# A change to a kernel

A Trainium2 kernel in raw Bass. Each change is traced through the code before it is run; then its result is given, and at the end why.

## The inputs

From the reference program:

~~~python
D_MODEL = 1024
BATCH = 1
SEQ = 1024
DEPTH = 1
CHUNK = 64
EPS = 1e-6
SSD_HEADS = 16
SSD_HEAD_DIM = 64
SSD_INNER = SSD_HEADS * SSD_HEAD_DIM
SSD_GROUPS = 4
SSD_HPG = SSD_HEADS // SSD_GROUPS
SSD_STATE = 128
SSD_CONV = 4
SSD_CONV_CH = SSD_INNER + 2 * SSD_GROUPS * SSD_STATE
HG_HEADS = 8
HG_KDIM = 128
HG_VDIM = 128
HG_K = HG_HEADS * HG_KDIM
HG_V = HG_HEADS * HG_VDIM
MIX_WIDTH = SSD_INNER + HG_V
IN_SIZES = (SSD_INNER, SSD_CONV_CH, SSD_HEADS, HG_K, HG_K, HG_V, HG_V)
IN_COLS = SSD_INNER + SSD_CONV_CH + SSD_HEADS + 2 * HG_K + 2 * HG_V
PEER_HEADS = 8
PEER_KEYS = 128
PEER_EXPERTS = PEER_KEYS * PEER_KEYS
PEER_TOPK = 16
PEER_QDIM = 256
PEER_HALF = PEER_QDIM // 2
PEER_BLOCK = 128
kernel_name = "hymba_ssd_hgrn2_peer_block"
_drawn_inputs = setup_inputs
def setup_inputs(seed: int = 0) -> dict:
    key = jax.random.key(seed)
    ks = jax.random.split(key, 20)
    f32 = jnp.float32
    nrm = lambda k, shape, sc: jax.random.normal(k, shape, f32) * sc
    dt0 = jnp.exp(jax.random.uniform(ks[4], (DEPTH, SSD_HEADS), f32, np.log(1e-3), np.log(1e-1)))
    return {
        "x": nrm(ks[0], (BATCH, SEQ, D_MODEL), 1.0),
        "ln_mix_w": 1.0 + nrm(ks[1], (DEPTH, D_MODEL), 0.05),
        "w_in": nrm(ks[2], (DEPTH, D_MODEL, IN_COLS), D_MODEL ** -0.5),
        "conv_w": nrm(ks[3], (DEPTH, SSD_CONV, SSD_CONV_CH), SSD_CONV ** -0.5),
        "conv_b": nrm(ks[5], (DEPTH, SSD_CONV_CH), 0.02),
        "dt_bias": dt0 + jnp.log(-jnp.expm1(-dt0)),
        "a_log": jnp.log(jax.random.uniform(ks[6], (DEPTH, SSD_HEADS), f32, 1.0, 16.0)),
        "d_skip": 1.0 + nrm(ks[7], (DEPTH, SSD_HEADS), 0.1),
        "ssd_norm_w": 1.0 + nrm(ks[8], (DEPTH, SSD_INNER), 0.05),
        "lb_logits": 1.0 + nrm(ks[9], (DEPTH + 1, HG_K), 0.1),
        "hg_norm_w": 1.0 + nrm(ks[10], (DEPTH, HG_V), 0.05),
        "w_out": nrm(ks[11], (DEPTH, MIX_WIDTH, D_MODEL), MIX_WIDTH ** -0.5),
        "ln_ffn_w": 1.0 + nrm(ks[12], (DEPTH, D_MODEL), 0.05),
        "w_query": nrm(ks[13], (DEPTH, D_MODEL, PEER_HEADS * PEER_QDIM), D_MODEL ** -0.5),
        "sub_keys": nrm(ks[14], (DEPTH, PEER_HEADS, 2, PEER_KEYS, PEER_HALF), PEER_HALF ** -0.5),
        "u_table": nrm(ks[15], (DEPTH, PEER_EXPERTS, D_MODEL), D_MODEL ** -0.5),
        "v_table": nrm(ks[16], (DEPTH, PEER_EXPERTS, D_MODEL), 0.5),
        "ln_final_w": 1.0 + nrm(ks[17], (D_MODEL,), 0.05),
    }
def setup_inputs(seed=0):
    import zlib
    import numpy as np
    out = dict(_drawn_inputs(seed))
    spreads = {}
    factors = {'lb_logits': 4.035}
    for name, (base, spread) in spreads.items():
        noise = np.random.default_rng([zlib.crc32(name.encode()), seed]).standard_normal(out[name].shape)
        drawn = base * np.exp(spread * noise) if base else spread * noise
        out[name] = __import__('jax').numpy.asarray(drawn.astype(out[name].dtype))
    for name, factor in factors.items():
        out[name] = (out[name] * factor).astype(out[name].dtype)
    return out
~~~

## The kernel

This version passes the check below. Parts that the changes do not touch are left out, as marked.

~~~python
from contextlib import ExitStack
import concourse.bass as bass
from concourse import mybir
ALU = mybir.AluOpType
ACT = mybir.ActivationFunctionType
AX = mybir.AxisListType
F32 = mybir.dt.float32
U32 = mybir.dt.uint32
P = 128
SEQ, D = 1024, 1024
NB = SEQ // P
KT = D // P
EPS = 1e-6
HALF, HC = SEQ // 2, NB // 2
GROUPS, HPG, HD = 4, 4, 64
XW = HPG * HD
# ... lines 17 to 23 left out
HEADS = 8
HG_COLS = 4 * P
HG_PARTS = [slice(0, P), slice(P, 2 * P), slice(2 * P, HG_COLS)]
HG_PIECES = 2 + NB // 2
HEAD_PARTS = [[0], [1], [2, 3], [4, 5]]
LEVELS = 7
MIX = 2 * D
# ... lines 31 to 36 left out
DB = NB // 2
# ... lines 38 to 40 left out
GE = 8
NG = KEYS // GE
SLOTS = 2 * GE
UT = 3
# ... lines 45 to 47 left out
RING = 5
OB = 3
SELB = 64
MB = DB - 1
PAIR = 2 * DB * P
LOW = -3.0e38
def cols(c):
    return slice(c * P, (c + 1) * P)
# ... lines 56 to 73 left out
def past(count):
    return count + 1
# ... lines 76 to 103 left out
        right = m[:, :, 1, :]
# ... lines 105 to 114 left out
def input_norm(nc, x, ln_w, w_ssd, C, hnT, w_group, group_in):
    with ExitStack() as ctx:
        def sb(name, shape, dt=F32):
            return ctx.enter_context(nc.sbuf_tensor("nrm_" + name, shape, dt))
# ... lines 119 to 127 left out
        ss = sb("ss", [P, NB])
        rs = sb("rs", [P, NB])
        lnw = sb("lnw", [P, KT])
        BANKS = 4
        ps = ctx.enter_context(nc.psum_tensor("nrm_ps", [P, BANKS, 512], F32))
# ... lines 133 to 204 left out
        def sb(name, shape, dt=F32):
            return ctx.enter_context(nc.sbuf_tensor("head_" + name, shape, dt))
# ... lines 207 to 219 left out
        self.gs = [sb("gs0", [P, HC, P])]
        self.gend = sb("gend", [P, NB])
        self.G, self.k, self.q, self.ke, self.qs = [[flat[:, i * HALF:(i + 1) * HALF]] for i in range(5)]
        self.W = [flat[:, 5 * HALF:(5 + LEVELS) * HALF].rearrange("p (j l) -> p j l", j=LEVELS)]
# ... lines 224 to 227 left out
        self.q_ready, self.v_ready, self.g_ready = sem("q_ready"), sem("v_ready"), sem("g_ready")
        self.span, self.decayed, self.weighted = sem("span"), sem("decayed"), sem("weighted")
        self.own_prep = sem("own_prep")
    def second(self, nc, ctx):
        def sb(name, shape):
            return ctx.enter_context(nc.sbuf_tensor("head_" + name, shape, F32))
# ... lines 234 to 239 left out
def heads_act(nc, act, H, n, half, part, raw):
    raw_q, raw_f, raw_g = raw
    G, W = H.G[half], H.W[half]
# ... lines 243 to 248 left out
    elif part in (1, 2):
# ... lines 250 to 258 left out
def heads_dve(nc, dve, prep, H, u, half, part, reset, raw_v):
    n = u * 2 + half
    G, W, k, q, ke, qs = H.G[half], H.W[half], H.k[half], H.q[half], H.ke[half], H.qs[half]
# ... lines 262 to 301 left out
def ssd(nc, w, w_in, w_ssd, par, w_hg, lb_logits, C, hnT, Y, spent, hw, H):
    with ExitStack() as ctx:
        def sb(name, shape, dt=F32):
            return ctx.enter_context(nc.sbuf_tensor("ssd_" + name, shape, dt))
# ... lines 306 to 311 left out
        def psum(name, shape):
            return ctx.enter_context(nc.psum_tensor("ssd_" + name, shape, F32))
# ... lines 314 to 328 left out
        awide = sb("awide", [P, HPG, P])
        natural = sb("natural", [P, 3 * P])
        dec = sb("dec", [P, HPG, P])
        att = sb("att", [P, HPG, P])
# ... lines 333 to 336 left out
        state = sb("state", [P, HPG, HD])
        ps_piece = psum("ps_piece", [P, 2, 512])
        ps_cb = psum("ps_cb", [P, 512])
        ps_turn = psum("ps_turn", [P, 512])
        ps_rows = psum("ps_rows", [P, HPG, P])
        ps_y = psum("ps_y", [P, 2, HPG, HD])
        ps_state = psum("ps_state", [P, 512])
# ... lines 344 to 346 left out
        piece_made, piece_out = sem("piece_made"), sem("piece_out")
# ... lines 348 to 353 left out
        stage_a, natural_out = sem("stage_a"), sem("natural_out")
        diff_ready, dec_ready, att_ready = sem("diff_ready"), sem("dec_ready"), sem("att_ready")
        stage_b, chunk_done, state_ready = sem("stage_b"), sem("chunk_done"), sem("state_ready")
# ... lines 357 to 363 left out
        def _(sp):
# ... lines 365 to 372 left out
            with sp.Fori(1, GROUPS) as u:
                for i, part in enumerate(SSD_PARTS):
                    sp.wait_ge(piece_made, past(u * 2 * SSD_PIECES - (SSD_PIECES - 2 * i - 1 if i < CT else 0)))
                    sp.dma_start(w[:, :, part], w_ssd[bass.ds(u, 1), :, :, part].rearrange("o p k c -> p (o k) c")
# ... lines 377 to 381 left out
        def _(pool):
            nc.gpsimd.memset(raw[:, 0, :, 0:PAD], 0.0).then_inc(padded, 1)
            with pool.Fori(0, GROUPS) as u:
                for c in range(NB):
                    if c % HC == 0:
# ... lines 387 to 393 stand in the diff
            def piece(u, half, p):
                if half == 0 and (p % 2 == 0 or p == 1):
                    pe.wait_ge(w_in[p // 2 if p % 2 == 0 else CT], (u + 1) * 16)
                n = (u * 2 + half) * SSD_PIECES + p
                if not (isinstance(n, int) and n < 2):
                    pe.wait_ge(piece_out, past(n - 1))
                bank = ps_piece[:, p % 2, :]
                for k in range(KT):
                    if p % 2 == 0:
                        i = p // 2
                        mm = nc.tensor.matmul(bank, w[:, k, i * P:(i + 1) * P],
                                              hnT[:, half, k, :],
                                              start=(k == 0), stop=(k == KT - 1))
                    else:
                        mm = nc.tensor.matmul(bank[:, 0:XW + HPG], hnT[:, half, k, cols(p // 2)],
                                              w[:, k, CT * P:SSD_COLS], start=(k == 0), stop=(k == KT - 1))
                mm.then_inc(piece_made, 1)
            def head_piece(half, p):
                pe.wait_ge(head_in, 16 * KT)
                pe.wait_ge(piece_out, past(GROUPS * 2 * SSD_PIECES + half * HG_PIECES + p - 1))
                bank = ps_piece[:, p % 2, :]
                for kt in range(KT):
                    wk = first_weights(Y, kt)
                    if p < 2:
                        mm = nc.tensor.matmul(bank, wk[:, p * P:(p + 1) * P], hnT[:, half, kt, :],
                                              start=(kt == 0), stop=(kt == KT - 1))
                    else:
                        mm = nc.tensor.matmul(bank[:, 0:2 * P], hnT[:, half, kt, cols(p - 2)],
                                              wk[:, 2 * P:4 * P], start=(kt == 0), stop=(kt == KT - 1))
                mm.then_inc(piece_made, 1)
            def sums(n, half):
# ... lines 425 to 428 left out
                nc.tensor.matmul(ps_sum[:, 0:m], C["tri"][:], av, start=True, stop=True)
                nc.tensor.matmul(ps_sum[:, m:2 * m], C["ones"][:], av, start=True, stop=True).then_inc(summed, 1)
            def body(u, last):
                for c in range(NB):
                    half = c // HC
                    if c % HC == 0:
                        pe.wait_ge(activated, past((u * 2 + half + 1) * CT))
                    pe.wait_ge(wide_ready, past(u * NB + c + 1))
                    pe.wait_ge(att_ready, past(u * NB + c))
# ... lines 438 to 446 stand in the diff
                    else:
                        for p in HEAD_PARTS[c % HC]:
                            head_piece(half, p)
                    if c % HC == HC - 2 and not (last and half == 1):
                        sums(u * 2 + half + 1, 1 - half)
                    pe.wait_ge(state_ready, past(u * NB + c + 1))
                    pe.wait_ge(chunk_done, past(u * NB + c))
                    pe.wait_ge(att_ready, past(u * NB + c + 1))
                    nc.tensor.matmul(ps_y[:, 0].rearrange("p r d -> p (r d)"), xc[:, 3, cols(c)],
                                     state[:].rearrange("p r d -> p (r d)"), start=True, stop=True)
                    for r in range(HPG):
                        nc.tensor.matmul(ps_y[:, 1, r, :], att[:, r, :], xdt[:, r, :], start=True, stop=True)
                    nc.tensor.matmul(ps_state[:, 0:XW], natural[:, 2 * P:3 * P],
                                     xdte[:].rearrange("p r d -> p (r d)"), start=True, stop=True).then_inc(stage_b, 1)
            for half in range(2):
                for p in range(SSD_PIECES):
                    piece(0, half, p)
# ... lines 464 to 466 left out
        def _(act):
# ... lines 468 to 470 left out
            def out(u, half, p):
# ... lines 472 to 475 left out
                if p % 2 == 0:
                    nc.scalar.activation(raw[:, half, p // 2, PAD:PAD + HALF], ps_piece[:, p % 2, :],
                                         ACT.Copy).then_inc(piece_out, 1)
                else:
                    nc.scalar.activation(rawz[:, half * HC + p // 2, :], ps_piece[:, p % 2, 0:XW + HPG],
                                         ACT.Copy).then_inc(piece_out, 1)
            def head_out(half, p):
                act.wait_ge(piece_made, past(GROUPS * 2 * SSD_PIECES + half * HG_PIECES + p + 1))
                bank = ps_piece[:, p % 2, 0:HALF if p < 2 else 2 * P]
                nc.scalar.activation(first_piece(Y, half, p), bank, ACT.Copy).then_inc(piece_out, 1)
# ... lines 486 to 505 left out
            def body(u, last):
                for c in range(NB):
                    half = c // HC
                    act.wait_ge(stage_a, past(u * NB + c + 1))
                    act.wait_ge(chunk_done, past(u * NB + c))
                    nc.scalar.activation(natural[:], ps_turn[:, 0:3 * P], ACT.Copy).then_inc(natural_out, 1)
# ... lines 512 to 541 left out
        def _(dve):
# ... lines 543 to 601 left out
            def body(u, last):
                pu = pr[:, bass.ds(u, 1), :].rearrange("p o c -> p (o c)")
                for c in range(NB):
# ... lines 605 to 608 left out
                    if c == 0:
                        dve.wait_ge(stage_b, past(u * NB))
                        nc.vector.memset(state[:], 0.0).then_inc(state_ready, 1)
                    def wide(ap):
                        return ap[:, c, :].unsqueeze(2).to_broadcast([P, HPG, HD])
                    dve.wait_ge(stage_a, past(u * NB + c + 1))
                    dve.wait_ge(stage_b, past(u * NB + c))
# ... lines 616 to 627 left out
                    nc.vector.tensor_tensor(att[:], dec[:], ps_cb[:, 0:P].unsqueeze(1).to_broadcast([P, HPG, P]),
                                            ALU.mult).then_inc(att_ready, 1)
                    if not (last and half == 1):
                        prepare(u + half, 1 - half, c % HC)
                    else:
                        if c % HC == 0:
# ... lines 634 to 637 left out
                            dve.wait_ge(piece_out, past(GROUPS * 2 * SSD_PIECES + HG_PIECES))
                        heads_dve(nc, dve, head_prep, H, 0, 0, c % HC, C["reset"][:, 0:HALF], first_raw(Y, 0)[3])
                    dve.wait_ge(stage_b, past(u * NB + c + 1))
                    own.done(nc.vector.tensor_tensor(state[:], state[:], wide(decay_all), ALU.mult))
                    ins = nc.vector.tensor_tensor(state[:], state[:],
                                                  ps_state[:, 0:XW].rearrange("p (r d) -> p r d", r=HPG), ALU.add)
                    own.done(ins)
                    if c < NB - 1:
                        dve.sem_inc(state_ready, 1)
                    own.done(nc.vector.tensor_tensor(y[:], ps_y[:, 0], wide(from_start), ALU.mult))
                    own.done(nc.vector.tensor_tensor(y[:], y[:], ps_y[:, 1], ALU.add))
                    own.done(nc.vector.tensor_tensor(y[:], y[:], skip[:], ALU.add))
                    own.done(nc.vector.tensor_tensor(
                        Y[:, c, bass.ds(u * XW, XW)], y[:].rearrange("p r d -> p (r d)"), zs[:, c, :], ALU.mult))
# ... lines 652 to 658 left out
def hgrn(nc, w_hg, C, hnT, Y, osq, ysq, sel, sel_zeroed, H):
    with ExitStack() as ctx:
        def sb(name, shape, dt=F32):
            return ctx.enter_context(nc.sbuf_tensor("hg_" + name, shape, dt))
# ... lines 663 to 668 left out
        def psum(name, shape):
            return ctx.enter_context(nc.psum_tensor("hg_" + name, shape, F32))
        H.second(nc, ctx)
        w = H.w
        raw_q = sb("raw_q", [P, SEQ])
        raw_f = sb("raw_f", [P, SEQ])
        raw_vg = sb("raw_vg", [P, NB, 2 * P])
        junk = sb("junk", [P, P])
# ... lines 677 to 683 stand in the diff
        ps_att = psum("ps_att", [P, LEVELS + 1, P])
        ps_turn = psum("ps_turn", [P, 512])
        ps_o = psum("ps_o", [P, 512])
        ps_state = psum("ps_state", [P, 512])
        piece_made, piece_out = sem("piece_made"), sem("piece_out")
        stage_a, stage_b, mask_done = sem("stage_a"), sem("stage_b"), sem("mask_done")
        ken_ready, att_ready, state_ready = sem("ken_ready"), sem("att_ready"), sem("state_ready")
        o_squared, o_gated, kept = sem("o_squared"), sem("o_gated"), sem("kept")
# ... lines 692 to 697 stand in the diff
            with eng.Fori(0, HEADS - 1) as u:
                body(u, False)
            body(HEADS - 1, True)
        @block.sync
        def _(sp):
            prime(sp, primed)
            with sp.Fori(2, HEADS) as u:
                for i, part in enumerate(HG_PARTS):
                    sp.wait_ge(piece_made, past(u * 2 * HG_PIECES - (HG_PIECES - i - 1 if i < 2 else 0)))
                    sp.dma_start(w[:, :, part], w_hg[bass.ds(u, 1), :, :, part].rearrange("o p k c -> p (o k) c")
# ... lines 708 to 713 left out
        def _(pe):
            def piece(u, half, p):
                if half == 0 and p <= 2:
                    pe.wait_ge(H.w_in[p], u * 16)
                n = (u * 2 + half) * HG_PIECES + p
                pe.wait_ge(piece_out, past(n - 1))
                bank = ps_piece[:, p % 2, :]
                for kt in range(KT):
                    if p < 2:
                        mm = nc.tensor.matmul(bank, w[:, kt, p * P:(p + 1) * P],
                                              hnT[:, half, kt, :],
                                              start=(kt == 0), stop=(kt == KT - 1))
                    else:
# ... lines 727 to 757 stand in the diff
        def _(act):
            def first_out(half, p):
                place = (raw_q, raw_f)[p][:, half * HALF:(half + 1) * HALF] if p < 2 else raw_vg[:, half * HC + p - 2, :]
                nc.scalar.activation(place, first_piece(Y, half, p), ACT.Copy).then_inc(piece_out, 1)
            def out(u, half, p):
                n = u * 2 + half
                act.wait_ge(piece_made, past(n * HG_PIECES + p + 1))
                if p < 2:
                    nc.scalar.activation((raw_q, raw_f)[p][:, half * HALF:(half + 1) * HALF], ps_piece[:, p % 2, :],
                                         ACT.Copy).then_inc(piece_out, 1)
                else:
                    if p == 2:
                        act.wait_ge(H.v_ready, past(n - 1))
                    nc.scalar.activation(raw_vg[:, half * HC + p - 2, :], ps_piece[:, p % 2, 0:2 * P],
                                         ACT.Copy).then_inc(piece_out, 1)
            def prepare(n, half, part):
                if part == 3:
                    return
                if part == 0:
# ... lines 777 to 804 stand in the diff
                act.dma_start(sel[:, pairs, 0:P // SELB].rearrange("a i q two t -> a i (q two t)"),
                              zero[:].unsqueeze(1).to_broadcast([P, KEYS // 4, 2 * P])).then_inc(sel_zeroed, 16)
            act.sem_inc(piece_out, HG_PIECES)
            for p in range(HG_PIECES):
# ... lines 809 to 811 left out
        def _(dve):
            prep = Own(dve, H.own_prep, 1)
            nc.vector.memset(masked[:], 0.0).then_inc(cleared, 1)
            dve.wait_ge(cleared, past(1))
            def prepare(u, half, part):
                if part == 0:
# ... lines 818 to 853 stand in the diff
            heads(dve, body)
            dve.wait_ge(kept, past(HEADS))
def need(eng, sem, count):
    if count > 0:
        eng.wait_ge(sem, count)
class Route:
    def __init__(self, nc, ctx):
        def sb(name, shape, dt=F32):
            return ctx.enter_context(nc.sbuf_tensor("route_" + name, shape, dt))
        def sem(name):
            return ctx.enter_context(nc.semaphore("route_" + name))
        self.ut = sb("ut", [P, 2, KT, P])
        self.wk = sb("wk", [P, WK])
        self.xg = sb("xg", [P, KT, 2 * P])
        self.qs = sb("qs", [P, 2, 2 * P])
# ... lines 869 to 882 left out
        flat = self.ut[:].rearrange("p s k c -> p (s k c)")
# ... lines 884 to 960 left out
def mix_out(nc, x, w_out, mix_w, ffn_w, w_route, sel, sel_zeroed, C, Y, osq, ysq, xnT, R):
    with ExitStack() as ctx:
        def sb(name, shape, dt=F32):
            return ctx.enter_context(nc.sbuf_tensor("mo_" + name, shape, dt))
# ... lines 965 to 970 left out
        def psum(name, shape):
            return ctx.enter_context(nc.psum_tensor("mo_" + name, shape, F32))
# ... lines 973 to 976 left out
        ss = sb("ss", [P, NB])
# ... lines 978 to 1057 left out
                        mm = nc.tensor.transpose(bank[:, j, :], Y[:, b, k * P:(k + 1) * P], C["ident"][:])
# ... lines 1059 to 1065 left out
                    mm = nc.tensor.transpose(ps_x[:, j, :], Y[:, b, D + k * P:D + (k + 1) * P], C["ident"][:])
# ... lines 1067 to 1129 left out
        def _(act):
# ... lines 1131 to 1159 left out
            for b in range(NB):
# ... lines 1161 to 1181 left out
                nc.scalar.activation(Y[:, b, D:MIX], Y[:, b, 0:D], ACT.Square,
                                     accum_out=ss[:, b:b + 1]).then_inc(h_squared, 1)
# ... lines 1184 to 1223 left out
        def _(dve):
# ... lines 1225 to 1262 left out
            for b in range(NB):
# ... lines 1264 to 1266 left out
                nc.vector.tensor_tensor(Y[:, b, 0:D], ps_h[:].rearrange("p a c -> p (a c)"), xr,
                                        ALU.add).then_inc(h_ready, 1)
# ... lines 1269 to 1273 left out
                nc.vector.tensor_scalar(ss[:, b:b + 1], ss[:, b:b + 1], 1.0 / D, EPS, ALU.mult,
                                        ALU.add).then_inc(h_meaned, 1)
# ... lines 1276 to 1280 left out
                nc.vector.scalar_tensor_tensor(out=Y[:, b, D:MIX], in0=Y[:, b, 0:D], scalar=rs[:, b:b + 1], in1=fw,
# ... lines 1282 to 1286 left out
def peer(nc, w_route, u_cols, v_cols, u_rows, v_rows, fin_w, sel, C, Y, hnT, R, out):
    with ExitStack() as ctx:
        def sb(name, shape, dt=F32):
            return ctx.enter_context(nc.sbuf_tensor("peer_" + name, shape, dt))
        def sem(name):
            return ctx.enter_context(nc.semaphore("peer_" + name))
        def psum(name, shape):
            return ctx.enter_context(nc.psum_tensor("peer_" + name, shape, F32))
        ur = sb("ur", [P, RING, D])
        vr = sb("vr", [P, RING, D])
        va = sb("va", [P, GE, D // 2])
# ... lines 1298 to 1300 left out
        first_key = sb("first_key", [P, MB * P], U32)
# ... lines 1302 to 1309 left out
        ps_q = psum("ps_q", [P, 2, 2 * P])
        ps_s = psum("ps_s", [P, 2, 2, KEYS])
        ps_t = psum("ps_t", [P, 4, P])
        ps_d = psum("ps_d", [P, 2, 512])
        ps_o = psum("ps_o", [P, OB, 512])
        xT = hnT[:, 0]
        vb = hnT[:, 1]
        ut, wk, qs, xg, picks = [R.ut[:, 0], R.ut[:, 1], ut2[:]], R.wk, R.qs, R.xg, R.picks
        fw = wk[:, 0:D]
        mflat = mt[:].rearrange("p s c -> p (s c)")
        hot_a = [mflat[:, i * 512:(i + 1) * 512].rearrange("p (q c) -> p q c", q=4) for i in range(2)]
        hot_b = [mflat[:, 1024 + i * 512:1024 + (i + 1) * 512].rearrange("p (q c) -> p q c", q=4) for i in range(2)]
# ... lines 1322 to 1328 stand in the diff
            return DB + r // (2 * PH * TOPK) * 2 + r // TOPK % 2
        def ht(e, tb=None):
            s = e % GE
            cut = slice(0, 512) if tb is None else cols(tb)
            return Y[:, s // 2, D + s % 2 * 512:D + (s % 2 + 1) * 512][:, cut]
        def v_tile(e, half):
            return (va[:], vb)[half][:, e % GE, :]
        def m_tile(e):
            return mt[:, e // 2 % 2, :].rearrange("p (q two t) -> p q two t", two=2, t=SELB)[:, :, e % 2, :]
        fw_in = sem("fw_in")
        split_done, pick_turned, pick_out = sem("split_done"), sem("pick_turned"), sem("pick_out")
        hot_a_ready, hot_b_ready, sel_made, staged = sem("hot_a_ready"), sem("hot_b_ready"), sem("sel_made"), sem("staged")
        last_apart, last_ready = sem("last_apart"), sem("last_ready")
        sel_out = [sem(f"sel_out{i}") for i in range(4)]
        x_turned, x_out = sem("x_turned"), sem("x_out")
        u_in, m_in, v_in = ([sem(f"u_in{i}") for i in range(UT)], [sem(f"m_in{i}") for i in range(2)],
# ... lines 1345 to 1354 left out
        M_GROUPS = MB * P // 4
        PER_BATCH = SELB // 4
        HALVES = 2 * MB * P // SELB
# ... lines 1358 to 1360 left out
        def sel_stores(i):
            return 16 * stage_parts(i) * ((HALVES - 1 - i) // 4 + 1)
# ... lines 1363 to 1379 left out
            return 2 if m == 0 else 4
        @block.sync
        def _(sp):
            sp.dma_start(wk[:, 0:WQ], w_route[1, :, 0:WQ]).then_inc(R.wq_in[1], 16)
# ... lines 1384 to 1389 stand in the diff
                for i in range(parts):
                    bs = slice(i * 4 // parts, (i + 1) * 4 // parts)
# ... lines 1392 to 1400 stand in the diff
            for g in range(NG):
                for e in range(g * GE + UT, min((g + 1) * GE + UT, KEYS)):
                    sp.wait_ge(s_made, e - UT + 1)
                    sp.dma_start(ut[e % UT], u_cols[e]).then_inc(u_in[e % UT], 16)
                    if e == (g + 1) * GE - 1:
                        need(sp, o_made, g * GE)
                        sp.dma_start(vb, v_cols[g, 1]).then_inc(v_in[1], 16)
                if g + 1 < NG:
                    sp.wait_ge(o_made, g * GE + GE // 2)
                    sp.dma_start(va[:], v_cols[g + 1, 0]).then_inc(v_in[0], 16)
            sp.wait_ge(written, NB * 16)
        @block.gpsimd
        def _(pool):
            def u_row(r):
                pool.wait_ge(R.routed, DU + r // TOPK + 1)
                need(pool, dot_done, r - RING + 1)
                pool.indirect_dma_start(ur[:, r % RING, :], None, u_rows,
                                        bass.IndirectOffsetOnAxis(ap=index[:, r // TOPK % 4, r % TOPK:r % TOPK + 1], axis=0)
                                        ).then_inc(got_u[r % RING], 16)
            def v_row(r):
                pool.wait_ge(R.routed, DU + r // TOPK + 1)
                need(pool, comb_done, r - RING + 1)
# ... lines 1423 to 1431 stand in the diff
                for r in (2 * p + RING, 2 * p + 1 + RING):
                    if r < ROWS:
                        u_row(r)
# ... lines 1435 to 1438 left out
        def _(pe):
            def query(i):
# ... lines 1441 to 1443 left out
                for p in range(2):
                    for k in range(KT):
                        mm = nc.tensor.matmul(ps_q[:, p, :], wq[:, k, p * P:(p + 1) * P], xg[:, k, :],
                                              start=(k == 0), stop=(k == KT - 1))
                mm.then_inc(R.q_made, 1)
            def score(i):
# ... lines 1450 to 1452 left out
                for j in range(2):
                    for p in range(2):
                        mm = nc.tensor.matmul(ps_s[:, j, p, :], qs[:, p, cols(j)], wkeys[:, p, :],
                                              start=True, stop=True)
                mm.then_inc(R.scores_made, 1)
            def turn_x(r):
                b, part = DB + 2 + r // 2, r % 2
                need(pe, x_out, r)
                pe.wait_ge(pick_out, MB)
                for j in range(4):
                    k = part * 4 + j
                    mm = nc.tensor.transpose(ps_t[:, j, :], Y[:, b, D + k * P:D + (k + 1) * P], C["ident"][:])
                mm.then_inc(x_turned, 1)
            def turn_picks(b):
                pe.wait_ge(split_done, 1)
                need(pe, pick_out, b)
                for i, part in enumerate((D_FIRST, D_SECOND, D_GATE)):
                    mm = nc.tensor.transpose(ps_t[:, i, :], picks[part][:, cols(DB - MB + b)], C["ident"][:])
                mm.then_inc(pick_turned, 1)
            turn_picks(0)
            turn_picks(1)
            for j in range(M_GROUPS):
# ... lines 1475 to 1480 left out
                for q in range(4):
                    mm = nc.tensor.matmul(ps_o[:, j % 2, q * P:(q + 1) * P], hot_a[j % 2][:, q, :], hot_b[j % 2][:, q, :],
                                          start=True, stop=True)
                mm.then_inc(sel_made, 1)
            pe.wait_ge(staged, 2 * M_GROUPS)
            for slot in range(PAIRS):
# ... lines 1487 to 1495 left out
                if s < GE:
# ... lines 1497 to 1499 left out
                    for k in range(KT):
                        mm = nc.tensor.matmul(ps_d[:, e % 2, :], ut[e % UT][:, k, :], xT[:, k, :],
                                              start=(k == 0), stop=(k == KT - 1))
                    mm.then_inc(s_made, 1)
                else:
# ... lines 1505 to 1509 left out
                    for j in range(GE):
# ... lines 1511 to 1513 left out
                        mm = nc.tensor.matmul(ps_o[:, o % OB, :], ht(e, tb), v_tile(e, half),
# ... lines 1515 to 1517 left out
        def _(act):
# ... lines 1519 to 1526 left out
            def gates(n):
                act.wait_ge(R.best_ready, n + 1)
                nc.scalar.activation(R.gx[:], R.best[:], ACT.Exp, bias=R.neg[:],
                                     accum_out=R.gsum[:]).then_inc(R.gates_ready, 1)
# ... lines 1531 to 1588 left out
            def square(f):
# ... lines 1590 to 1595 left out
                nc.scalar.activation(Y[:, b, D:MIX], Y[:, b, 0:D], ACT.Square,
                                     accum_out=fss[:, f:f + 1]).then_inc(f_squared, 1)
# ... lines 1598 to 1764 left out
def block_program(nc, x, ln_w, w_ssd, par, w_hg, lb_logits, w_out, mix_w, ffn_w, w_route, u_cols, v_cols, u_rows, v_rows,
                  fin_w, sel, out):
    with ExitStack() as ctx:
        C = {n: ctx.enter_context(nc.sbuf_tensor(n, [P, P], F32)) for n in ("ident", "ones", "tri", "below")}
        hnT = ctx.enter_context(nc.sbuf_tensor("hnT", [P, 2, KT, HALF], F32))
        Y = ctx.enter_context(nc.sbuf_tensor("Y", [P, NB, MIX], F32))
# ... lines 1771 to 1773 left out
        with nc.sbuf_tensor("reset", [P, SEQ], F32) as reset, nc.sbuf_tensor("lmask", [P, LEVELS + 1, P], F32) as lmask:
            C["reset"], C["lmask"] = reset, lmask
            with nc.sbuf_tensor("w_group", [P, KT, SSD_COLS], F32) as w_group, ExitStack() as held:
# ... lines 1777 to 1836 left out
~~~

## The check

Each version is built for the chip and then run in the instruction-level simulator with its race detector on. The run must end, and the outputs must be finite and agree with the reference within bounds. A version can fail by a data race, a semaphore race, a deadlock, NaN or inf, wrong values, a read of memory that it has not written, or a refusal by the build. The simulator fills memory that was never written with NaN and refuses most reads of bytes that still belong to an earlier tile. The race detector takes semaphore waits and drains, with what follows from them, as order. Queue order serves between TensorE's matmuls and transposes, except in the row-tile case below; on another engine it does not order a compute instruction's write after an earlier compute instruction's read, whatever the distance. It also counts as data races, when nothing orders them, two engines on one PSUM bank and 32-partition quadrant, reads included; two matmuls from different row tiles of one tiling mode into one bank and quadrant; and two Pool instructions in which different Q7 cores both read or both write the same 16 partitions, the cores being counted from each operand's start partition. A wait on an engine's compute instruction covers its earlier compute instructions. Most reads of SBUF or PSUM bytes last written under another tensor's name are refused, padding included.

## Change 1, to the kernel above

~~~diff
--- before.py
+++ after.py
@@ -387,7 +387,7 @@
                         pool.wait_ge(dt_ready, past(u * 2 + c // HC + 1))
                     pool.wait_ge(stage_a, past(u * NB + c))
                     nc.gpsimd.tensor_tensor(awide[:], a[:, c, :].unsqueeze(2).to_broadcast([P, HPG, P]),
-                                            C["ones"][:].unsqueeze(1).to_broadcast([P, HPG, P]),
+                                            C["tri"][:].unsqueeze(1).to_broadcast([P, HPG, P]),
                                             ALU.mult).then_inc(wide_ready, 1)
         @block.tensor
         def _(pe):
@@ -438,9 +438,8 @@
                     nc.tensor.matmul(ps_cb[:, 0:P], xc[:, 2, cols(c)], xc[:, 3, cols(c)], start=True, stop=True)
                     for i in range(3):
                         nc.tensor.transpose(ps_turn[:, i * P:(i + 1) * P], xc[:, i, cols(c)], C["ident"][:])
-                    for r in range(HPG):
-                        mm = nc.tensor.matmul(ps_rows[:, r, :], awide[:, r, :], C["tri"][:], start=True, stop=True)
-                    mm.then_inc(stage_a, 1)
+                    nc.tensor.matmul(ps_rows[:].rearrange("p r l -> p (r l)"), C["ones"][:],
+                                     awide[:].rearrange("p r l -> p (r l)"), start=True, stop=True).then_inc(stage_a, 1)
                     if not last:
                         piece(u + 1, half, 2 * (c % HC))
                         piece(u + 1, half, 2 * (c % HC) + 1)
@@ -677,7 +676,9 @@
         ss = sb("ss", [P, NB])
         masked = sb("masked", [P, LEVELS + 1, P])
         att = sb("att", [P, P])
+        att2 = sb("att2", [P, P])
         ken = sb("ken", [P, P])
+        ken2 = sb("ken2", [P, P])
         state = sb("state", [P, P])
         zero = sb("zero", [P, 2 * P])
         ps_piece = psum("ps_piece", [P, 2, 512])
@@ -692,6 +693,10 @@
         cleared, y_squared = sem("cleared"), sem("y_squared")
         zero_ready = plain_sem("zero_ready")
         block = ctx.enter_context(nc.Block())
+        def att_bank(c, lag):
+            return ps_piece[:].rearrange("p b (j l) -> p (b j) l", l=P) if lag and c % 2 else ps_att
+        def turn_bank(c, lag):
+            return ps_turn[:, P:2 * P] if lag and c % 2 else ps_turn[:, 0:P]
         def part_of(t, c):
             return t[c // HC][:, cols(c % HC)]
         def heads(eng, body):
@@ -727,31 +732,44 @@
                         mm = nc.tensor.matmul(bank[:, 0:2 * P], hnT[:, half, kt, cols(p - 2)],
                                               w[:, kt, 2 * P:4 * P], start=(kt == 0), stop=(kt == KT - 1))
                 mm.then_inc(piece_made, 1)
+            def first_stage(u, c, lag):
+                half = c // HC
+                if c % HC == 0:
+                    pe.wait_ge(H.weighted, past((u * 2 + half + 1) * (LEVELS + 2)))
+                    pe.wait_ge(H.v_ready, past(u * 2 + half + 1))
+                pe.wait_ge(att_ready, past(u * NB + c - lag))
+                pe.wait_ge(ken_ready, past(u * NB + c - lag))
+                bank, turn = att_bank(c, lag), turn_bank(c, lag)
+                for j in range(LEVELS):
+                    weighted = H.W[half][:, j, cols(c % HC)]
+                    right = weighted.rearrange("p (b two h) -> p b two h", two=2, h=P >> (j + 1))
+                    nc.tensor.matmul(bank[:, j, 0:P // 2], weighted, right[:, :, 1, :], start=True, stop=True)
+                nc.tensor.matmul(bank[:, LEVELS, :], part_of(H.k, c), part_of(H.q, c), start=True, stop=True)
+                nc.tensor.transpose(turn, part_of(H.ke, c), C["ident"][:]).then_inc(stage_a, 1)
+            def second_stage(u, c, lag):
+                half = c // HC
+                ken_c, att_c = (ken2 if c % 2 and lag else ken), (att2 if c % 2 and lag else att)
+                pe.wait_ge(state_ready, past(u * NB + c + 1))
+                pe.wait_ge(o_gated, past(u * NB + c))
+                pe.wait_ge(o_squared, past(u * NB + c))
+                pe.wait_ge(ken_ready, past(u * NB + c + 1))
+                nc.tensor.matmul(ps_state[:, 0:P], ken_c[:], H.v[half][:, c % HC, :], start=True, stop=True)
+                nc.tensor.matmul(ps_o[:, 0:P], part_of(H.qs, c), state[:], start=True, stop=False)
+                pe.wait_ge(att_ready, past(u * NB + c + 1))
+                nc.tensor.matmul(ps_o[:, 0:P], att_c[:], H.v[half][:, c % HC, :], start=False,
+                                 stop=True).then_inc(stage_b, 1)
             def body(u, last):
+                if last:
+                    pe.wait_ge(piece_out, past(HEADS * 2 * HG_PIECES))
+                    first_stage(u, 0, 1)
                 for c in range(NB):
-                    half = c // HC
-                    if c % HC == 0:
-                        pe.wait_ge(H.weighted, past((u * 2 + half + 1) * (LEVELS + 2)))
-                        pe.wait_ge(H.v_ready, past(u * 2 + half + 1))
-                    pe.wait_ge(att_ready, past(u * NB + c))
-                    pe.wait_ge(ken_ready, past(u * NB + c))
-                    for j in range(LEVELS):
-                        weighted = H.W[half][:, j, cols(c % HC)]
-                        right = weighted.rearrange("p (b two h) -> p b two h", two=2, h=P >> (j + 1))
-                        nc.tensor.matmul(ps_att[:, j, 0:P // 2], weighted, right[:, :, 1, :], start=True, stop=True)
-                    nc.tensor.matmul(ps_att[:, LEVELS, :], part_of(H.k, c), part_of(H.q, c), start=True, stop=True)
-                    nc.tensor.transpose(ps_turn[:, 0:P], part_of(H.ke, c), C["ident"][:]).then_inc(stage_a, 1)
                     if not last:
+                        first_stage(u, c, 0)
                         for p in HEAD_PARTS[c % HC]:
-                            piece(u + 1, half, p)
-                    pe.wait_ge(state_ready, past(u * NB + c + 1))
-                    pe.wait_ge(o_gated, past(u * NB + c))
-                    pe.wait_ge(o_squared, past(u * NB + c))
-                    pe.wait_ge(ken_ready, past(u * NB + c + 1))
-                    nc.tensor.matmul(ps_state[:, 0:P], ken[:], H.v[half][:, c % HC, :], start=True, stop=True)
-                    nc.tensor.matmul(ps_o[:, 0:P], part_of(H.qs, c), state[:], start=True, stop=False)
-                    pe.wait_ge(att_ready, past(u * NB + c + 1))
-                    nc.tensor.matmul(ps_o[:, 0:P], att[:], H.v[half][:, c % HC, :], start=False, stop=True).then_inc(stage_b, 1)
+                            piece(u + 1, c // HC, p)
+                    elif c + 1 < NB:
+                        first_stage(u, c + 1, 1)
+                    second_stage(u, c, 1 if last else 0)
             pe.sem_inc(piece_made, 2 * HG_PIECES)
             heads(pe, body)
         @block.scalar
@@ -777,28 +795,36 @@
                     act.wait_ge(piece_out, past((n + 1) * HG_PIECES))
                 hb, ht = slice(half * HC, (half + 1) * HC), slice(half * HALF, (half + 1) * HALF)
                 heads_act(nc, act, H, n, half, part, (raw_q[:, ht], raw_f[:, ht], raw_vg[:, hb, P:2 * P]))
+            def ken_out(u, c, lag):
+                act.wait_ge(stage_a, past(u * NB + c + 1))
+                act.wait_ge(stage_b, past(u * NB + c - lag))
+                nc.scalar.activation((ken2 if lag and c % 2 else ken)[:], turn_bank(c, lag), ACT.Copy).then_inc(ken_ready, 1)
+            def square_out(u, c):
+                act.wait_ge(o_gated, past(u * NB + c + 1))
+                if c == 0:
+                    act.wait_ge(kept, past(u))
+                act.wait_ge(o_squared, past(u * NB + c))
+                nc.scalar.activation(junk[:], ps_o[:, 0:P], ACT.Square,
+                                     accum_out=ss[:, c:c + 1]).then_inc(o_squared, 1)
             def body(u, last):
+                if last:
+                    ken_out(u, 0, 1)
                 for c in range(NB):
                     half = c // HC
-                    act.wait_ge(stage_a, past(u * NB + c + 1))
-                    act.wait_ge(stage_b, past(u * NB + c))
-                    nc.scalar.activation(ken[:], ps_turn[:, 0:P], ACT.Copy).then_inc(ken_ready, 1)
                     if not last:
+                        ken_out(u, c, 0)
                         for p in HEAD_PARTS[c % HC]:
                             out(u + 1, half, p)
                     if not (last and half == 1):
                         prepare(u * 2 + half + 1, 1 - half, c % HC)
+                    if last and c + 1 < NB:
+                        ken_out(u, c + 1, 1)
+                    square_out(u, c)
                     if last and half == 1:
                         for b in (2 * (c % HC), 2 * (c % HC) + 1):
                             act.wait_ge(y_squared, past(b))
                             nc.scalar.activation(raw_f[:], Y[:, b, 0:D], ACT.Square,
                                                  accum_out=ysq[:, b:b + 1]).then_inc(y_squared, 1)
-                    act.wait_ge(o_gated, past(u * NB + c + 1))
-                    if c == 0:
-                        act.wait_ge(kept, past(u))
-                    act.wait_ge(o_squared, past(u * NB + c))
-                    nc.scalar.activation(junk[:], ps_o[:, 0:P], ACT.Square,
-                                         accum_out=ss[:, c:c + 1]).then_inc(o_squared, 1)
             act.wait_ge(zero_ready, 1)
             for part in range(P // SELB):
                 pairs = slice(part * KEYS // 4, (part + 1) * KEYS // 4)
@@ -818,36 +844,49 @@
                     dve.wait_ge(piece_out, past((u * 2 + half + 1) * HG_PIECES))
                 heads_dve(nc, dve, prep, H, u, half, part, C["reset"][:, half * HALF:(half + 1) * HALF],
                           raw_vg[:, half * HC:(half + 1) * HC, 0:P])
+            def attend(u, c, lag):
+                bank = att_bank(c, lag)
+                dve.wait_ge(stage_a, past(u * NB + c + 1))
+                for j in range(LEVELS):
+                    h = P >> (j + 1)
+                    def right(ap):
+                        return ap[:, j, :].rearrange("p (b two h) -> p b two h", two=2, h=h)[:, :, 1, :]
+                    nc.vector.tensor_tensor(right(masked[:]), bank[:, j, 0:P // 2].rearrange("p (b h) -> p b h", h=h),
+                                            right(C["lmask"][:]), ALU.mult)
+                nc.vector.tensor_tensor(masked[:, LEVELS, :], bank[:, LEVELS, :], C["lmask"][:, LEVELS, :],
+                                        ALU.mult).then_inc(mask_done, 1)
+                dve.wait_ge(mask_done, past(u * NB + c + 1))
+                dve.wait_ge(stage_b, past(u * NB + c - lag))
+                nc.vector.tensor_reduce((att2 if lag and c % 2 else att)[:], masked[:].rearrange("p j l -> p l j"), AX.X,
+                                        ALU.add).then_inc(att_ready, 1)
+            def advance(u, c):
+                half = c // HC
+                if c % HC == 0:
+                    dve.wait_ge(H.g_ready, past(u * 2 + half + 1))
+                dve.wait_ge(stage_b, past(u * NB + c + 1))
+                if c < NB - 1:
+                    dve.wait_ge(state_ready, past(u * NB + c + 1))
+                    nc.vector.scalar_tensor_tensor(out=state[:], in0=state[:], scalar=H.gend[:, c:c + 1],
+                                                   in1=ps_state[:, 0:P], op0=ALU.mult,
+                                                   op1=ALU.add).then_inc(state_ready, 1)
+                nc.vector.tensor_tensor(Y[:, c, bass.ds(D + u * P, P)], ps_o[:, 0:P], H.gs[half][:, c % HC, :],
+                                        ALU.mult).then_inc(o_gated, 1)
             def body(u, last):
                 dve.wait_ge(stage_b, past(u * NB))
                 nc.vector.memset(state[:], 0.0).then_inc(state_ready, 1)
+                if last:
+                    attend(u, 0, 1)
                 for c in range(NB):
                     half = c // HC
-                    if c % HC == 0:
-                        dve.wait_ge(H.g_ready, past(u * 2 + half + 1))
-                    dve.wait_ge(stage_a, past(u * NB + c + 1))
-                    for j in range(LEVELS):
-                        h = P >> (j + 1)
-                        def right(ap):
-                            return ap[:, j, :].rearrange("p (b two h) -> p b two h", two=2, h=h)[:, :, 1, :]
-                        nc.vector.tensor_tensor(right(masked[:]), ps_att[:, j, 0:P // 2].rearrange("p (b h) -> p b h", h=h),
-                                                right(C["lmask"][:]), ALU.mult)
-                    nc.vector.tensor_tensor(masked[:, LEVELS, :], ps_att[:, LEVELS, :], C["lmask"][:, LEVELS, :],
-                                            ALU.mult).then_inc(mask_done, 1)
-                    dve.wait_ge(mask_done, past(u * NB + c + 1))
-                    dve.wait_ge(stage_b, past(u * NB + c))
-                    nc.vector.tensor_reduce(att[:], masked[:].rearrange("p j l -> p l j"), AX.X,
-                                            ALU.add).then_inc(att_ready, 1)
+                    if not last:
+                        attend(u, c, 0)
                     if not (last and half == 1):
                         prepare(u + half, 1 - half, c % HC)
-                    dve.wait_ge(stage_b, past(u * NB + c + 1))
-                    if c < NB - 1:
-                        dve.wait_ge(state_ready, past(u * NB + c + 1))
-                        nc.vector.scalar_tensor_tensor(out=state[:], in0=state[:], scalar=H.gend[:, c:c + 1],
-                                                       in1=ps_state[:, 0:P], op0=ALU.mult,
-                                                       op1=ALU.add).then_inc(state_ready, 1)
-                    nc.vector.tensor_tensor(Y[:, c, bass.ds(D + u * P, P)], ps_o[:, 0:P], H.gs[half][:, c % HC, :],
-                                            ALU.mult).then_inc(o_gated, 1)
+                    if last and c + 1 < NB and c != HC - 1:
+                        attend(u, c + 1, 1)
+                    advance(u, c)
+                    if last and c == HC - 1:
+                        attend(u, c + 1, 1)
                 dve.wait_ge(o_squared, past((u + 1) * NB))
                 nc.vector.tensor_scalar(osq[:, :, bass.ds(u, 1)].rearrange("p c o -> p (c o)"), ss[:], 1.0, None,
                                         ALU.mult).then_inc(kept, 1)
@@ -1322,7 +1361,7 @@
         Q = KEYS // 2 * SELB // 4
         def wide(t):
             return t.rearrange("p k c -> p (k c)").rearrange("p (e d) -> p e d", d=D)
-        stage = [wide(va[:]), wide(vb), Y[:, 0:4, D:MIX], ur[:, 0:4, :]]
+        stage = [wide(va[:]), wide(vb), Y[:, 0:4, D:MIX], vr[:, 0:4, :]]
         wq = wk[:, 0:WQ].rearrange("p (k c) -> p k c", k=KT)
         wkeys = wk[:, WQ:WK].rearrange("p (a c) -> p a c", a=2)
         def row_block(r):
@@ -1384,6 +1423,10 @@
             sp.dma_start(wk[:, WQ:WK], w_route[1, :, WQ:WK]).then_inc(R.keys_in[1], 16)
             for x in range(HALVES):
                 batch, hh = x // 2, x % 2
+                if x == HALVES - 2:
+                    sp.wait_ge(pick_turned, MB)
+                    for e in range(UT):
+                        sp.dma_start(ut[e], u_cols[e]).then_inc(u_in[e], 16)
                 sp.wait_ge(staged, 2 * (PER_BATCH * (batch + 1) - 1) + hh + 1)
                 to = sel[:, hh * 32:(hh + 1) * 32, (DB - MB) * P // SELB + batch].rearrange("a i two t -> a i (two t)")
                 parts = stage_parts(x % 4)
@@ -1392,9 +1435,6 @@
                     sp.dma_start(to[:, i * 32 // parts:(i + 1) * 32 // parts, :],
                                  stage[x % 4][:, bs, :].rearrange("p g (i f) -> p (g i) f", f=2 * SELB)
                                  ).then_inc(sel_out[x % 4], 16)
-            sp.wait_ge(pick_turned, MB)
-            for e in range(UT):
-                sp.dma_start(ut[e], u_cols[e]).then_inc(u_in[e], 16)
             for i in range(2):
                 sp.wait_ge(sel_out[i], sel_stores(i))
             sp.dma_start(va[:], v_cols[0, 0]).then_inc(v_in[0], 16)
@@ -1423,9 +1463,9 @@
                 pool.indirect_dma_start(vr[:, r % RING, :], None, v_rows,
                                         bass.IndirectOffsetOnAxis(ap=index[:, r // TOPK % 4, r % TOPK:r % TOPK + 1], axis=0)
                                         ).then_inc(got_v[r % RING], 16)
-            pool.wait_ge(sel_out[3], sel_stores(3))
             for r in range(RING):
                 u_row(r)
+            pool.wait_ge(sel_out[3], sel_stores(3))
             for r in range(RING):
                 v_row(r)
             for p in range(PAIRS):
~~~

### Trace

**1. Hunks in order.**
- a. `ssd` Pool: `awide` is multiplied by `C["tri"]` instead of `C["ones"]`.
- b. `ssd` PE: four matmuls into `ps_rows[:, r, :]` become one, `ones` stationary, `awide` moving, N = 512; it carries `stage_a`.
- c. `hgrn`: new SBUF `att2`, `ken2`.
- d. `att_bank` (odd chunk with lag: `ps_piece` viewed [P, 8, 128]) and `turn_bank` (odd chunk with lag: `ps_turn[:, P:2*P]`, else `ps_turn[:, 0:P]`).
- e. PE: `first_stage`/`second_stage`; for u = 7 stage one runs a chunk ahead, with waits on `att_ready` and `ken_ready` lowered by 1.
- f. ACT: `ken_out`, `square_out`; the `y_squared` block moves after `square_out`.
- g. DVE: `attend`, `advance`; the `g_ready` wait moves into `advance`.
- h. `peer`: `stage[3]` moves from `ur` to `vr`.
- i. SP: the `ut` loads move into the loop at x = HALVES−2.
- j. Pool: the `u_row` calls move ahead of the `sel_out[3]` wait.

**2. Hunks a, b: same values?** Old: out[m, l] = Σ_k a[k, r]·1·tri[k, l] for every m. New: out[m, (r l)] = Σ_k 1·a[k, r]·tri[k, l]. Identical. `ps_rows` is 4·128·4 = 2048 bytes, one bank, so N = 512 fits. `stage_a` still rises once per chunk, on the last matmul, and Pool's `wait_ge(stage_a, past(u*NB + c))` still covers the read of `awide`. Closed.

**3. Heads u = 0..6.** With lag 0 the waits, banks and buffers equal the old ones. The `g_ready` wait now stands in `advance`, ahead of the only printed read of `H.gs` in `body`. The order on ACT is unchanged when `last` is false.

**4. Counts for u = 7.** u·NB = 56 and `past(n)` = n+1, so every semaphore waited for through `past` starts at 1. After head 6, `stage_a`, `stage_b`, `att_ready` and `ken_ready` stand at 57. Chunk c's event raises its semaphore to 58+c.
- PE order: F0, F1, S0, F2, S1, …, F7, S6, S7.
- ACT order: K0, [prepare, K1, Q0], [prepare, K2, Q1], …
- F(c) waits `ken_ready >= past(56 + c - 1)` = 56+c, which is K(c−2) done. The same holds for `att_ready` and attend(c−2).

**5. `att_bank`: is reuse ordered?** F(c) writes `ps_att` (even c) or `ps_piece` (odd c); the last reader of that buffer is attend(c−2), covered by 56+c. F0 waits 56 only, but follows S(6,7), which waited `att_ready >= 57` and `ken_ready >= 57`. The earlier ACT reads of `ps_piece` are covered by `pe.wait_ge(piece_out, past(HEADS * 2 * HG_PIECES))` = 97. Two pieces of 512 fp32 give 8 slots of 128, matching LEVELS+1 = 8. `ps_att` and `ps_piece` are separate tensors of whole banks. Closed by those waits.

**6. `turn_bank`: do the two places share a bank?** `ps_turn = psum("ps_turn", [P, 512])` is 2048 bytes a partition, one bank. Columns 0:128 and 128:256 both lie in it, over all 128 partitions, so all four quadrants.
- K0: `act.wait_ge(stage_a, 58)`, then reads `ps_turn[:, 0:P]`, raising `ken_ready` to 58.
- F1: waits `att_ready >= 57` and `ken_ready >= 57`, both met since head 6. It then issues `nc.tensor.transpose(turn, ...)` into `ps_turn[:, P:2*P]`.
- Between F0 and F1, PE has no other wait: c = 1 skips the `H.weighted` and `H.v_ready` waits, and S0, with its `ken_ready >= 58`, comes after F1.
- K0's other wait, `stage_b >= 56`, is old. ACT therefore does not wait for F1 (`stage_a` 59) before K0.

So neither K0 nor F1's transpose is ordered after the other. The Trainium skill's page "PSUM — Partial Sum Buffer" states that two engines on one bank and quadrant collide even at different addresses, and that guarding goes by bank and quadrant. The check counts the same pair as a data race. The old code waited `past(u*NB + c)` = 58 for c = 1, which covered K0; the lag removes that.

Middle trip: F3 waits `ken_ready >= 59` (K1). It follows S1, which waits 59 as well. K2 raises 60 and waits `stage_a >= 60` and `stage_b >= 58`. F3 also waits `att_ready >= 59`, and S1 waits `o_squared >= 58` (Q0), which ACT issues before K2. Nothing covers K2, so F3 meets it in the same bank. Last trip: F7 against K6, likewise. The fault appears first at u = 7, F1 against K0.

**7. `ken`/`ken2`, `att`/`att2`.** K(c) waits `stage_b >= 56+c`, which is S(c−2) done, the last reader of that buffer. K0 overwrites `ken` read by S(6,7) with a wait of only 56, but its `stage_a >= 58` is F0's final instruction, which covers PE's earlier ones. attend(0) has the same cover, plus `stage_b >= 57` at the head of `body`. `ken2` is first written by K1 and `att2` by attend(1); S1 reads them after waits of 59. `masked` is rewritten by attend(1) after the reduce of attend(0), with only `prepare` between. The own waits inside `heads_dve` might cover that, and its lines are left out. For c ≥ 4 `advance` waits `stage_b` for S(c), which waited on attend(c)'s `att_ready`, but attend(c+1) precedes `advance(c)`. Its `stage_a` wait covers F(c+1), which follows S(c−1) and so only attend(c−1). At c = 4, attend(5) directly follows attend(4), and its writes to `masked` are not ordered after attend(4)'s reduce. This is a second race, later than step 6.

**8. Deadlock?** PE issues F4 before S3, and F4 needs `H.weighted` and `H.v_ready` for half 1. DVE at c = 3 runs `prepare` part 3 before `advance(3)`, and attend(4) is placed after it. ACT runs its `prepare` parts before K4. Q2 precedes K4 on ACT, so S3's `o_squared` wait can be met. The inner waits of `heads_dve` and `heads_act` are left out; the printed lines show no cycle.

**9. `peer`.** MB = 3, HALVES = 2·3·128/64 = 12. The `ut` loads keep `sp.wait_ge(pick_turned, MB)` and now issue at x = 10. Other readers of the memory aliasing `R.ut` are in lines left out. `vr[:, 0:4, :]` has the shape of `ur[:, 0:4, :]`, and `pool.wait_ge(sel_out[3], sel_stores(3))` precedes the first `v_row`. `ur` is no longer a stage, so the early `u_row` calls need no such wait. The stage writers are left out. All of this runs after `hgrn`.

**10. Space.** `att2` and `ken2` add 1024 bytes a partition; the total cannot be formed. PSUM is unchanged: 2+2+1+1+1 = 7 banks.

**11. Weighing.** The `ssd` rewrite and heads 0..6 hold. The first fault met is the unordered pair on the single bank of `ps_turn`: F1's transpose on TensorE against K0's copy on ScalarE in head 7, present on every schedule. The `masked` overwrite at attend(5) comes later and is of the same kind. The forecast is a data race, a PSUM bank conflict.

Verdict before the run: it fails with a data race (chance of passing: 3 in 100).

### Result

The version failed with a data race.

~~~text
PsumBankConflict: PSUM bank conflict (core 0): Activation READ(hg_ps_turn) and the earlier PE WRITE(hg_ps_turn) both use PSUM bank 4, partitions 0-31, and nothing orders them: the earlier instruction is PE instruction #2402 and engine Activation is only synchronized with PE instructions through #2393.
Prior Instruction I-3444 :  PE Matmult out=[dt.float32@hg_ps_turn_set+128:[[512, 128], [1, 128]]] in=[dt.float32@ident_set:[[128, 128], [1, 128]], dt.float32@w_group_set+1664:[[6176, 128], [1, 128]]] start_tensor_calc=True stop_tensor_calc=True is_transpose=True tile_size=(128, 128) tile_position=(0, 0)  update:S[hg_stage_a]++1
Current Instruction I-3831 : ACT Activation wait:S[hg_stage_b]>=56 out=[dt.float32@hg_ken_set:[[128, 128], [1, 128]]] in=[dt.float32@hg_ps_turn_set:[[512, 128], [1, 128]], 0, 1, 0] func=ActivationFunctionType.Copy  update:S[hg_ken_ready]++1
~~~

## Trying a fix

Step 6 found this: #2402 is F1's transpose into `ps_turn` columns from 128, the Activation read is K0, synchronized through #2393. A second bank is one repair that keeps the lag; seven of eight are used. Step 7's `masked` overwrite is mended by waiting for the preceding reduce.

~~~diff
--- before.py
+++ after.py
@@ -684,4 +684,5 @@
         ps_piece = psum("ps_piece", [P, 2, 512])
         ps_att = psum("ps_att", [P, LEVELS + 1, P])
+        ps_turn2 = psum("ps_turn2", [P, 512])
         ps_turn = psum("ps_turn", [P, 512])
         ps_o = psum("ps_o", [P, 512])
@@ -697,5 +698,5 @@
             return ps_piece[:].rearrange("p b (j l) -> p (b j) l", l=P) if lag and c % 2 else ps_att
         def turn_bank(c, lag):
-            return ps_turn[:, P:2 * P] if lag and c % 2 else ps_turn[:, 0:P]
+            return ps_turn2[:, 0:P] if lag and c % 2 else ps_turn[:, 0:P]
         def part_of(t, c):
             return t[c // HC][:, cols(c % HC)]
@@ -848,4 +849,5 @@
                 bank = att_bank(c, lag)
                 dve.wait_ge(stage_a, past(u * NB + c + 1))
+                dve.wait_ge(att_ready, past(u * NB + c))
                 for j in range(LEVELS):
                     h = P >> (j + 1)
~~~

F1 and K0 now use different banks, and F(c) waits for K(c-2) before it reuses one. The `att_ready` wait counts only earlier reduces on VectorE, so it cannot deadlock, and it orders `masked`. PSUM rises to exactly eight banks, if no left-out line of `hgrn` holds another. The main remaining risk is the peer hunk: the early `ut` and `ur` loads may overwrite aliased data whose last accesses stand in left-out lines. Chance of passing: 77 in 100.

The patched version passed the check.

The run confirms that the patched version ends race-free in the simulator; it was not run on a chip. It cures the bank conflict and keeps the lag, giving up only the last free PSUM bank. By the check's rule, under which queue order on VectorE does not order a write after an earlier read, the `att_ready` wait is needed under lag; in heads 0 to 6 it adds no order, since `advance` waits for `stage_b`. No run tested that wait, or the `peer` hunks, alone.

## Why change 1 failed

The rule that decides the case comes from the Trainium skill's page "PSUM — Partial Sum Buffer": two engines on one bank and 32-partition quadrant collide even at different columns. The earlier passing kernel was protected by waiting `ken_ready >= past(u * NB + c)` before the next transpose, which held it behind the copy. A chip would be harmed whenever the two overlap: by that page a collision raises an error and the reader mostly gets wrong data (not run).

The trace in hindsight. Step 6 decided it, and the message confirms its pair. Step 7 named a second fault, the writes to `masked` in `attend` unordered after the previous reduce. The patched version does not have it: `dve.wait_ge(att_ready, past(u * NB + c))` waits in head 7 for 57+c, the value the reduce of chunk c−1 raises. No run shows that race. Steps 7 (chunks with `prepare` between), 8 and 9 rested on left-out lines. The patched version leaves the stage order and `peer` unchanged, so its pass settles the deadlock and `peer` doubts for the simulator only.

To carry over. When a PSUM result is double-buffered by running TensorE a chunk ahead and lowering its wait by one, compute the bank of each of the two places: two column ranges of one 2 KiB bank, where they share a 32-partition quadrant, still need an ordering between the writer and the other engine's read. List also the single SBUF buffers whose rewrite the old wait order covered.
